# A change to a kernel

A Trainium2 kernel in raw Bass. Each change is traced through the code before it is run; then its result is given, and at the end why.

## The inputs

From the reference program:

~~~python
D_MODEL = 1024
BATCH = 1
SEQ = 256
DEPTH = 2
DEC_BATCH = 8
DEC_SEQ = 4
PAST_LEN = 2048
PAGE_SIZE = 128
D_MIX = 2 * D_MODEL
D_POOL = D_MIX // 4
POOL_WINDOWS = (2, 4, 8, 16)
POOL_GROUPS = len(POOL_WINDOWS)
POOL_GROUP = D_POOL // POOL_GROUPS
POOL_BUF = max(POOL_WINDOWS) - 1
D_SSM = D_MIX - D_POOL
HEAD_DIM = 64
N_HEADS = D_SSM // HEAD_DIM
N_GROUPS = 4
HEADS_PER_GROUP = N_HEADS // N_GROUPS
D_STATE = 128
CONV_W = 4
CHUNK = 128
D_XBC = D_SSM + 2 * N_GROUPS * D_STATE
D_IN_PROJ = D_POOL + D_SSM + D_XBC + N_HEADS
D_FF = 2816
N_EXPERTS = 8
TOP_K = 2
D_FF_EXPERT = 2816
N_DENSE = (DEPTH + 1) // 2
N_MOE = DEPTH // 2
ALPHA = (2.0 * DEPTH) ** 0.25
BETA = (8.0 * DEPTH) ** -0.25
LN_EPS = 1e-5
RMS_EPS = 1e-6
kernel_name = "pool_ssd_hybrid_decode_step"
~~~

The reference program's inputs, by name, type and shape:

~~~text
x_prompt: float32 [1, 256, 1024]
x_sample: float32 [8, 4, 1024]
state_pool: float32 [2, 8, 15, 512]
state_conv: float32 [2, 8, 3, 2560]
state_ssm: float32 [2, 8, 24, 64, 128]
w_in: float32 [2, 1024, 4632]
conv_w: float32 [2, 4, 2560]
conv_b: float32 [2, 2560]
dt_bias: float32 [2, 24]
A_log: float32 [2, 24]
D_skip: float32 [2, 24]
ssm_norm_w: float32 [2, 1536]
pool_w: float32 [2, 4, 128, 128]
pool_scale: float32 [2, 512]
w_out: float32 [2, 2048, 1024]
ln1_g: float32 [2, 1024]
ln1_b: float32 [2, 1024]
ln2_g: float32 [2, 1024]
ln2_b: float32 [2, 1024]
ffn_w_gate: float32 [1, 1024, 2816]
ffn_w_up: float32 [1, 1024, 2816]
ffn_w_down: float32 [1, 2816, 1024]
router_w: float32 [1, 1024, 8]
router_b: float32 [1, 8]
moe_w_gate: float32 [1, 8, 1024, 2816]
moe_w_up: float32 [1, 8, 1024, 2816]
moe_w_down: float32 [1, 8, 2816, 1024]
~~~

## The kernel

This version passes the check below. Parts that the changes do not touch are left out, as marked.

~~~python
from contextlib import ExitStack
import numpy as np
import concourse.bass as bass
from concourse import mybir
F32 = mybir.dt.float32
F32R = mybir.dt.float32r
I32 = mybir.dt.int32
ALU = mybir.AluOpType
ACT = mybir.ActivationFunctionType
AX = mybir.AxisListType
P = 128
D = 1024
SEQ = 256
NB, DL = 8, 4
NS = NB * DL
T = SEQ + NS
KD = D // P
D_POOL, D_SSM, N_STATE, N_GRP, NH, HD = 512, 1536, 128, 4, 24, 64
D_XBC = D_SSM + 2 * N_GRP * N_STATE
D_IN = D_POOL + D_SSM + D_XBC + NH
CW = 4
HIST = CW - 1
PB = 15
WINDOWS = (2, 4, 8, 16)
D_FF = 2816
NE = 8
DEPTH = 2
ALPHA = (2.0 * DEPTH) ** 0.25
LN_EPS, RMS_EPS = 1e-5, 1e-6
XT = D_XBC // P
ST = D_SSM // P
GT = ST // N_GRP
MT = (D_POOL + D_SSM) // P
FT = D_FF // P
HG = NH // N_GRP
CSEG = HIST + DL
CLINE = HIST + SEQ + NB * CSEG + 1
CS0 = HIST + SEQ
COUT = CLINE - 1 - HIST
PSEG = PB + DL
PLINE = PB + SEQ + NB * PSEG
PS0 = PB + SEQ
UNIT = 2048
RING = 3
AHEAD = 2
FFN_SET = 3 * [0, 1, 0] + [1, 0]
U_WIN, U_WOUT, U_GU, U_DN = 18, 8, 22, 11
L_BASE = (0, U_WIN + U_WOUT + U_GU + U_DN)
TILE_BANKS = 6
SCAT = (0, 1, 2, 3, 4, 7)
U_MOE = L_BASE[1] + U_WIN + U_WOUT
FCH = [(c * 512, min(512, D_FF - c * 512)) for c in range(6)]
def expert_units():
    out = []
    def down(c):
        f0, w = FCH[c]
        if w == 512:
            out.extend([("d", c, 0), ("d", c, 1)])
        else:
            out.append(("d", c, 2))
    for c, (f0, w) in enumerate(FCH):
        for kind in "gu":
            if w == 512:
                out.extend([(kind, c, 0), (kind, c, 1)])
            else:
                out.append((kind, c, 2))
        if c:
            down(c - 1)
    down(len(FCH) - 1)
    return out
EXPERT = expert_units()
U_EXP = len(EXPERT)
assert U_EXP % RING == 0
C_ID, C_TRI, C_TRI2, C_ONES, C_BLK2, C_STRI, C_IOTA = (i * P for i in range(7))
C_REV = 7 * P
C_INVC = C_REV + NE
C_BM = C_INVC + 4 * 16
C_VAL = C_BM + NB
C_N = C_VAL + 3
# ... lines 80 to 97 left out
R_CW, R_CB, R_NW, R_PS, R_A = 0, CW * XT, CW * XT + XT, CW * XT + XT + ST, CW * XT + XT + ST + N_GRP
R_L1G, R_L1B, R_L2G, R_L2B, R_B = 0, KD, 2 * KD, 3 * KD, 4 * KD
class Unit:
    def __init__(self, k, it=0, per=0):
        assert per % RING == 0
        self.slot = k % RING
        self.n = k + per * it if per else k
        self.round = k // RING + (per // RING) * it if per else k // RING
    @property
    def multiplied(self):
        return self.n + RING + 1
class Count:
    def __init__(self, sem):
        self.sem, self.n, self.it, self.per = sem, 0, 0, 0
    def value(self):
        return self.n + self.per * self.it if self.per else self.n
    def loop(self, it, per, times):
        return _Loop(self, it, per, times)
class _Loop:
    def __init__(self, count, it, per, times):
        self.c, self.new, self.times = count, (it, per), times
    def __enter__(self):
        c = self.c
        self.start = c.n
        c.it, c.per = self.new
        return c
    def __exit__(self, *error):
        c = self.c
        if error[0] is None:
            assert c.n - self.start == self.new[1], (c.n - self.start, self.new[1])
        c.n = self.start + self.new[1] * self.times
        c.it, c.per = 0, 0
class Order:
    def __init__(self, engine, sem):
        self.engine, self.own, self.last = engine, Count(sem), None
    def did(self, ins, event=None):
        c = event or self.own
        ins.then_inc(c.sem, 1)
        c.n += 1
        self.last = c
        return ins
    def sync(self):
        self.engine.wait_ge(self.last.sem, self.last.value())
def trunk(nc, x_prompt, x_sample, state_pool, state_conv, state_ssm, w_in, conv_w, conv_b, dt_bias, A_log, D_skip,
# ... lines 142 to 144 left out
    with ExitStack() as ctx:
        base = -(-nc.sbuf_base // 64) * 64
        end = nc.sbuf_usable_end
        def at(name, shape, offset, dt=F32):
            size = 4 * int(np.prod(shape[1:]))
            assert offset % 32 == 0, name
            assert base + offset + size <= end, (name, base + offset + size, end)
            return nc.alloc_sbuf_tensor_at(name, shape, dt, offset=base + offset)
        sems = {}
        def sem(name):
            if name not in sems:
                sems[name] = ctx.enter_context(nc.semaphore(name))
            return sems[name]
        class Memory:
            def __init__(self, o):
                self.o = o
            def take(self, name, shape, dt=F32):
                t = at(name, shape, self.o, dt)
                self.o += -(-4 * int(np.prod(shape[1:])) // 32) * 32
                return t
# ... lines 165 to 194 left out
        zer = m.take("zer", [P, T], F32R)
        arena = m.o
        def ar(o):
            return Memory(arena + o)
# ... lines 199 to 252 left out
        xtokh = m.take("xtokh", [P, 3, D], F32R)
        xtokl = m.take("xtokl", [P, 3, D], F32R)
        acc = m.take("acc", [P, 3, D])
        xgh = m.take("xgh", [P, KD, P], F32R)
        xgl = m.take("xgl", [P, KD, P], F32R)
        pick = m.take("pick", [P, 3, P], F32R)
        back = m.take("back", [P, 3 * P], F32R)
        gsl = [m.take(f"gsl{i}", [P, 512]) for i in range(2)]
        hex_ = [m.take(f"hex{i}", [P, 512]) for i in range(2)]
        assert True
        hTh = [m.take(f"hTh{i}", [P, 4, P], F32R) for i in range(2)]
        hTl = [m.take(f"hTl{i}", [P, 4, P], F32R) for i in range(2)]
        yf = m.take("yf", [P, D])
        yh = m.take("yh", [P, D], F32R)
        yl = m.take("yl", [P, D], F32R)
        gbc = m.take("gbc", [P, D])
        bbc = m.take("bbc", [P, D])
        gslot = m.take("gslot", [P, 8])
        rt = {n: m.take("rt_" + n, [P, 3, NE]) for n in ("lg", "c1", "oh1", "lg2", "c2", "oh2", "G", "M", "t")}
        posm = m.take("posm", [P, 3, NE])
        r3 = {n: m.take("r3_" + n, [P, 8]) for n in ("v1", "r1", "v2", "r2", "d", "e", "g1", "g2", "st0", "st1", "mv", "rs")}
        cnti = m.take("cnti", [P, 8], I32)
        stat = m.take("stat", [P, 12])
        bank = [ctx.enter_context(nc.psum_tensor(f"bank{i}", [P, 512], F32)) for i in range(8)]
# ... lines 277 to 282 left out
        iota = cst[:, C_IOTA:C_IOTA + P]
        def csamples(line, k0=0, n=DL):
            return line.rearrange("p (b k) -> p b k", k=CSEG)[:, :, k0:k0 + n]
        def by_sample(ap):
            return ap.rearrange("p (b k) -> p b k", k=DL)
# ... lines 288 to 290 left out
        used = sem("used")
        def split_hi(act, u):
            act.wait_ge(landed[u.slot], 16 * u.round + 16)
            act.wait_ge(used, u.n + 1)
            nc.scalar.copy(hi[u.slot][:, :], raw[u.slot][:, :]).then_inc(hi_done, 1)
        def split_lo(dve, u):
            dve.wait_ge(hi_done, u.n + 1)
            nc.vector.tensor_tensor(lo[u.slot][:, :], raw[u.slot][:, :], hi[u.slot][:, :].bitcast(F32),
                                    ALU.subtract).then_inc(split_done, 1)
        def three(out, wh, wl, mh, ml, start, stop):
            nc.tensor.matmul(out, wh, mh, start=start, stop=False, skip_group_check=True)
            nc.tensor.matmul(out, wh, ml, start=False, stop=False, skip_group_check=True)
            return nc.tensor.matmul(out, wl, mh, start=False, stop=stop, skip_group_check=True)
        def three_t(out, xh_, xl_, wh, wl, start, stop):
            nc.tensor.matmul(out, xh_, wh, start=start, stop=False, skip_group_check=True)
            nc.tensor.matmul(out, xl_, wh, start=False, stop=False, skip_group_check=True)
            return nc.tensor.matmul(out, xh_, wl, start=False, stop=stop, skip_group_check=True)
        def zero(out, n, m_=P):
            nc.tensor.matmul(out, zer[:, 0:m_], zer[:, 0:n], start=True, stop=False, skip_group_check=True)
        def add(out, a, b, stop=False):
            return nc.tensor.matmul(out, a, b, start=False, stop=stop, skip_group_check=True)
        def view(t, w):
            return t[:, :].rearrange("p (k c) -> p k c", c=w)
# ... lines 314 to 321 left out
        XCOL = D_POOL + D_SSM
        NL = 3 + DEPTH * 12 + 3
# ... lines 324 to 328 left out
            def first(out, src):
                nonlocal loads
                sp.dma_start(out, src).then_inc(q, 16)
                loads += 1
# ... lines 333 to 351 left out
            def load(u, w, src):
                sp.wait_ge(split_done, u.n + 1)
                sp.dma_start(view(raw[u.slot], w), src).then_inc(landed[u.slot], 16)
# ... lines 355 to 420 left out
        def tile_out(l, n):
            return TILE_BANKS + 2 * U_WIN * l + n
# ... lines 423 to 445 left out
                pool.wait_ge(sem("tile_out"), tile_out(l, XT))
# ... lines 447 to 452 left out
                pool.wait_ge(sem("tile_out"), tile_out(l, XT + N_GRP))
# ... lines 454 to 512 left out
        def _(act):
            A = nc.scalar
            ev = Order(act, sem("act_did"))
            C = {}
            def did(ins, name=None):
                if name is None:
                    return ev.did(ins)
                if name not in C:
                    C[name] = Count(sem(name))
                return ev.did(ins, C[name])
            for name, n in (("tile_out", TILE_BANKS), ("yf_done", 2)):
                A.sem_inc(sem(name), n)
                C[name] = Count(sem(name))
                C[name].n = n
# ... lines 527 to 540 left out
            for l in range(DEPTH):
# ... lines 542 to 557 left out
                def conv_in(u, j, c):
                    act.wait_ge(used, u.multiplied)
                    for h in range(2):
                        o = bank[2 * j + h]
                        cc = bass.ds(c + h, 1)
                        did(A.copy(xpad[:, cc, HIST:HIST + SEQ], o[:, 0:SEQ]))
                        did(A.copy(xpad[:, cc, CS0:CS0 + NB * CSEG].rearrange(
                            "p a (b k) -> p (a b) k", k=CSEG)[:, :, HIST:CSEG], by_sample(o[:, SEQ:T])), "tile_out")
                with act.Fori(0, 3) as i:
                    with C["tile_out"].loop(i, 6, 3), ev.own.loop(i, 6, 3):
# ... lines 568 to 580 left out
                                   by_sample(o[:, SEQ:T])), "tile_out")
                with act.Fori(0, 2) as i:
                    with C["tile_out"].loop(i, 6, 2):
# ... lines 584 to 588 left out
                                                 ACT.Silu), "tile_out")
# ... lines 590 to 660 left out
                def norm(v):
                    act.wait_ge(sem("ln_cent"), v + 1)
                    for h in range(2):
                        did(A.activation(lsq[:, 4 * h:4 * h + 4, :], res[:, 4 * h:4 * h + 4, :], ACT.Square), "ln_sq")
                    act.wait_ge(sem("ln_var"), v + 1)
                    did(A.activation(lnt[:, 0, :], lnt[:, 0, :], ACT.Sqrt), "ln_sqrt")
                    off = R_L2B if v % 2 else R_L1B
                    for d in range(KD):
                        act.wait_ge(sem("ln_scaled"), KD * v + d + 1)
                        bias = par_b[l][:, off + d:off + d + 1]
                        did(A.activation(xT[:, d, :], res[:, d, :], ACT.Identity, bias=bias))
                        did(A.activation(xh[:, d, :], res[:, d, :], ACT.Identity, bias=bias), "x_done")
                norm(2 * l)
                b += U_WOUT
                if l == 0:
                    def silus(up, s):
                        act.wait_ge(used, up.n + RING)
                        did(A.activation(sg[s][:, 0, :], bank[4 * s][:, 0:T], ACT.Silu))
                        did(A.activation(sg[s][:, 1, :], bank[4 * s + 1][:, 0:T], ACT.Silu), "silu_done")
                    def upper(s, f, nth):
                        act.wait_ge(sem("hf_done"), nth + 2)
                        did(A.copy(hh[:, f, :], hf[s][:, :, :]), "hh_done")
                    with act.Fori(0, 3) as i:
# ... lines 684 to 708 left out
                    did(A.mul(acc[0:n, a, 512 * h:512 * h + 512], o, ALPHA), "acc_begun")
            act.wait_ge(sem("rt_diff"), 1)
            did(A.activation(r3["e"][:, 0:3], r3["d"][:, 0:3], ACT.Exp), "rt_exp")
            def item(it, b, e, per):
                def unit(j):
                    return Unit(b + j, e, per)
                for h in range(2):
                    act.wait_ge(sem("xg_mm"), 4 * it + h + 1)
                    did(A.copy(xgh[:, 4 * h:4 * h + 4, :], bank[h][:, :].rearrange("p (k s) -> p k s", k=4)),
                        "xgh_done")
                act.wait_ge(sem("back_mm"), 2 * it + 1)
                did(A.copy(back[:, 0:T], bank[4][:, 0:T]), "back_done")
                act.wait_ge(sem("back_mm"), 2 * it + 2)
                did(A.copy(gslot[:, 0:1], bank[7][:, 0:1]), "back_done")
                def turned(c):
                    n = FCH[c][1] // P
                    act.wait_ge(sem("hT_mm"), 6 * it + c + 1)
                    did(A.copy(hTh[c % 2][:, 0:n, :], bank[4][:, 0:P * n].rearrange("p (f s) -> p f s", s=P)),
                        "hTh_done")
                for j in range(U_EXP):
                    split_hi(act, unit(j + AHEAD))
                    kind, c, h = EXPERT[j]
                    if kind == "g" and h:
                        act.wait_ge(used, unit(j).multiplied)
                        w = FCH[c][1]
                        did(A.activation(gsl[c % 2][:, 0:w], bank[c % 2][:, 0:w], ACT.Silu), "gate_done")
                        if c:
                            turned(c - 1)
                    if (kind, c, h) == ("d", 4, 0):
                        turned(5)
                act.wait_ge(used, unit(U_EXP - 1).multiplied)
                for h in range(2):
                    did(A.activation(yf[:, 512 * h:512 * h + 512], bank[5 + h][:, :], ACT.Copy,
                                     scale=gslot[:, 0:1]), "yf_done")
                ev.sync()
                did(A.copy(yh[:, :], yf[:, :]), "yh_done")
            def items(base):
                names = dict(xgh_done=2, back_done=2, hTh_done=6, gate_done=6, yf_done=2, yh_done=1)
                with act.Fori(0, NE) as e:
                    with ExitStack() as loops:
                        for name, per in names.items():
                            loops.enter_context(C.setdefault(name, Count(sem(name))).loop(e, per, NE))
                        item(e + base, U_MOE + base * U_EXP, e, U_EXP)
                ev.sync()
            items(0)
            act.wait_ge(sem("count_ready"), 1)
            over = act.value_load(cnti[0:1, 0:1], min_val=0, max_val=T)
# ... lines 756 to 763 left out
        def _(dve):
            V = nc.vector
            ev = Order(dve, sem("dve_did"))
            C = {}
            def did(ins, name=None):
                if name is None:
                    return ev.did(ins)
                if name not in C:
                    C[name] = Count(sem(name))
                return ev.did(ins, C[name])
            def loop(it, times, **names):
                stack = ExitStack()
                for name, per in names.items():
                    stack.enter_context(C.setdefault(name, Count(sem(name))).loop(it, per, times))
                return stack
            V.sem_inc(split_done, RING)
            for name, n in (("hf_done", 1), ("hl_done", 1), ("acc_added", 6)):
                V.sem_inc(sem(name), n)
                C[name] = Count(sem(name))
                C[name].n = n
# ... lines 784 to 788 left out
            for l in range(DEPTH):
# ... lines 790 to 794 left out
                def conv_tile(c, cc, nth):
                    dve.wait_ge(sem("tile_out"), tile_out(l, nth + 1))
                    did(V.tensor_scalar(conv[:, c, 0:COUT], xpad[:, c, 0:COUT], pa[:, cc(R_CW)], pa[:, cc(R_CB)],
                                        ALU.mult, ALU.add))
                    for k in range(1, CW):
                        ev.sync()
                        did(V.scalar_tensor_tensor(conv[:, c, 0:COUT], xpad[:, c, k:k + COUT],
                                                   pa[:, cc(R_CW + XT * k)], conv[:, c, 0:COUT], ALU.mult, ALU.add),
                            "conv_done" if k == CW - 1 else None)
# ... lines 804 to 818 left out
                dve.wait_ge(sem("tile_out"), tile_out(l, XT + N_GRP))
# ... lines 820 to 994 left out
                    def low(d):
                        dve.wait_ge(sem("x_done"), KD * (v + 1) + d + 1)
                        did(V.tensor_tensor(xl[:, d, :], xT[:, d, :], xh[:, d, :].bitcast(F32), ALU.subtract),
                            "x_ready")
# ... lines 999 to 1006 left out
                    def product(up, s, nth):
                        dve.wait_ge(used, up.multiplied)
                        dve.wait_ge(sem("hl_done"), nth + 1)
                        for h in range(2):
                            did(V.tensor_tensor(hf[s][:, h, :], sg[s][:, h, :], bank[4 * s + 2 + h][:, 0:T],
                                                ALU.mult), "hf_done" if h else None)
                    def lower(s, f, nth):
                        dve.wait_ge(sem("hh_done"), nth + 1)
                        did(V.tensor_tensor(hl[:, f, :], hf[s][:, :, :], hh[:, f, :].bitcast(F32), ALU.subtract),
                            "hl_done")
# ... lines 1017 to 1037 left out
            R = {k: t[:, :, :] for k, t in rt.items()}
            def col(name):
                return r3[name][:, 0:3]
            def wide(name):
                return r3[name][:, 0:3].unsqueeze(2).to_broadcast([P, 3, NE])
# ... lines 1043 to 1072 left out
            did(V.tensor_tensor(R["G"], R["oh2"], wide("g2"), ALU.mult))
            ev.sync()
            did(V.tensor_tensor(R["G"], R["G"], R["t"], ALU.add))
            did(V.tensor_tensor(R["M"], R["oh1"], R["oh2"], ALU.add))
            ev.sync()
            did(V.tensor_tensor(R["M"], R["M"], cst[:, C_VAL:C_VAL + 3].unsqueeze(2).to_broadcast([P, 3, NE]),
                                ALU.mult), "marks_ready")
            dve.wait_ge(sem("pos_mm"), 1)
            did(V.scalar_tensor_tensor(posm[:, :, :], bank[7][:, 0:3 * NE].rearrange("p (a e) -> p a e", a=3), 1.0,
                                       R["M"], ALU.add, ALU.mult))
            did(V.tensor_reduce(r3["r1"][:, 3:4], bank[7][:, 64:64 + NE], AX.X, ALU.max))
            ev.sync()
            did(V.tensor_scalar(posm[:, :, :], posm[:, :, :], -1.0, None, ALU.add))
            did(V.tensor_copy(cnti[:, 0:1], r3["r1"][:, 3:4]), "count_ready")
            for a in range(3):
                n = P if a < 2 else NS
                for h in range(2):
                    dve.wait_ge(sem("xtokh_done"), 2 * a + h + 1)
                    w = slice(512 * h, 512 * h + 512)
                    did(V.tensor_tensor(xtokl[0:n, a, w], bank[2 * a + h][0:n, :], xtokh[0:n, a, w].bitcast(F32),
                                        ALU.subtract), "xtokl_done")
            did(V.memset(back[:, T:3 * P].bitcast(F32), 0.0), "xtokl_done")
            ev.sync()
            def item(it, b, e, per):
                def unit(j):
                    return Unit(b + j, e, per)
                for a in range(3):
                    did(V.tensor_scalar(pick[:, a, :], iota, posm[:, a, bass.ds(e, 1)], None, ALU.is_equal),
                        "pick_ready")
                for h in range(2):
                    dve.wait_ge(sem("xg_mm"), 4 * it + 3 + h)
                    did(V.tensor_copy(xgl[:, 4 * h:4 * h + 4, :], bank[2 + h][:, :].rearrange("p (k s) -> p k s", k=4)),
                        "xgl_done")
                def turned(c):
                    n = FCH[c][1] // P
                    dve.wait_ge(sem("hTh_done"), 6 * it + c + 1)
                    did(V.tensor_tensor(hTl[c % 2][:, 0:n, :], bank[4][:, 0:P * n].rearrange("p (f s) -> p f s", s=P),
                                        hTh[c % 2][:, 0:n, :].bitcast(F32), ALU.subtract), "hTl_done")
                for j in range(U_EXP):
                    split_lo(dve, unit(j + AHEAD))
                    kind, c, h = EXPERT[j]
                    if kind == "g" and h and c:
                        turned(c - 1)
                    if kind == "u" and h:
                        w = FCH[c][1]
                        dve.wait_ge(used, unit(j).multiplied)
                        dve.wait_ge(sem("gate_done"), 6 * it + c + 1)
                        if c >= 2:
                            dve.wait_ge(sem("hT_mm"), 6 * it + c - 1)
                        did(V.tensor_tensor(hex_[c % 2][:, 0:w], gsl[c % 2][:, 0:w], bank[2 + c % 2][:, 0:w],
                                            ALU.mult), "h_ready")
                    if (kind, c, h) == ("d", 4, 0):
                        turned(5)
                dve.wait_ge(sem("yh_done"), it + 1)
                did(V.tensor_tensor(yl[:, :], yf[:, :], yh[:, :].bitcast(F32), ALU.subtract), "yl_done")
                for a in range(3):
                    n = P if a < 2 else NS
                    for h in range(2):
                        dve.wait_ge(sem("scat_mm"), 6 * it + 2 * a + h + 1)
                        w = slice(512 * h, 512 * h + 512)
                        did(V.tensor_tensor(acc[0:n, a, w], acc[0:n, a, w], bank[SCAT[2 * a + h]][0:n, :], ALU.add),
                            "acc_added")
                ev.sync()
            def items(base):
                with dve.Fori(0, NE) as e:
                    with loop(e, NE, pick_ready=3, xgl_done=2, hTl_done=6, h_ready=6, yl_done=1, acc_added=6):
                        item(e + base, U_MOE + base * U_EXP, e, U_EXP)
            dve.wait_ge(sem("acc_begun"), 6)
            items(0)
            over = dve.value_load(cnti[0:1, 0:1], min_val=0, max_val=T)
            with dve.If(over > P):
                for r in range(2):
                    did(V.tensor_scalar(posm[:, :, :], posm[:, :, :], -float(P), None, ALU.add), "posm_next")
                    ev.sync()
                    items(NE * (r + 1))
            dve.wait_ge(sem("ln_bc"), 32)
            for a in range(3):
                n = P if a < 2 else NS
# ... lines 1151 to 1168 left out
        def _(pe):
            M = nc.tensor
            def mm(out, a, b_, start=True, stop=True):
                return M.matmul(out, a, b_, start=start, stop=stop, skip_group_check=True)
            def turn(out, in_, k=P):
                return M.transpose(out, in_, ident[0:k, 0:k])
            M.sem_inc(used, RING)
# ... lines 1176 to 1187 left out
            for l in range(DEPTH):
# ... lines 1189 to 1199 left out
                def columns(u, j, free):
                    pe.wait_ge(split_done, u.n + RING + 1)
                    free()
                    for h in range(2):
                        for k in range(KD):
                            wh = view(hi[u.slot], 256)[:, k, P * h:P * h + P]
                            wl = view(lo[u.slot], 256)[:, k, P * h:P * h + P]
                            last = three(bank[j + h][:, 0:T], wh, wl, xh[:, k, :], xl[:, k, :], k == 0, k == KD - 1)
                    last.then_inc(used, 1)
# ... lines 1209 to 1211 left out
                                lambda: pe.wait_ge(sem("tile_out"), tile_out(l, 6 * i + 2 * j - 4)))
# ... lines 1213 to 1220 left out
                pe.wait_ge(sem("tile_out"), tile_out(l, 2 * U_WIN))
# ... lines 1222 to 1278 left out
                    def sums(g):
                        if g >= 2:
                            pe.wait_ge(sem("seg_ready"), 4 * q + g - 1)
                        for x in range(HG):
                            o = bank[2 * (g % 2) + x // 4][:, n * (x % 4):n * (x % 4) + n]
                            s_ = selc[:, HG * g + x:HG * g + x + 1].to_broadcast([NH, P])
                            mm(o, s_, cumTh[:, w], True, False)
                            last = mm(o, s_, cumTl[:, w], False, True)
                        last.then_inc(sem("bc_mm"), 1)
                    def inside(g):
                        k = 4 * q + g
                        pe.wait_ge(sem("decay_masked"), k + 1)
                        pe.wait_ge(sem("y_diag"), k)
                        for x in range(HG):
                            h = HG * g + x
                            last = mm(bank[5][HD * (x % 2):HD * (x % 2) + HD, n * (x // 2):n * (x // 2) + n],
                                      xdt[0:n, HD * h:HD * h + HD], dec[g % 2][0:n, x, 0:n])
                        last.then_inc(sem("ydiag_mm"), 1)
# ... lines 1297 to 1346 left out
                def rows(u, mh, ml, k0, start, stop):
                    pe.wait_ge(split_done, u.n + RING + 1)
                    for kk in range(2):
                        for d in range(KD):
                            wh = view(hi[u.slot], D)[:, kk, P * d:P * d + P]
                            wl = view(lo[u.slot], D)[:, kk, P * d:P * d + P]
                            kx = bass.ds(k0 + kk, 1) if not isinstance(k0, int) else slice(k0 + kk, k0 + kk + 1)
                            last = three(bank[d][:, 0:T], wh, wl, mh[:, kx, :], ml[:, kx, :],
                                         start and kk == 0, stop and kk == 1)
                    last.then_inc(used, 1)
# ... lines 1357 to 1362 left out
                def norm(v):
                    for d in range(KD):
                        pe.wait_ge(sem("ln_res"), KD * v + d + 1)
                        last = mm(bank[0][:, 0:T], ones, res[:, d, :], d == 0, d == KD - 1)
                    last.then_inc(sem("ln_mean"), 1)
                    for d in range(KD):
                        pe.wait_ge(sem("ln_sq"), 2 * v + d // 4 + 1)
                        last = mm(bank[1][:, 0:T], ones, lsq[:, d, :], d == 0, d == KD - 1)
                    last.then_inc(sem("ln_varmm"), 1)
                    pe.wait_ge(sem("x_ready"), KD * (v + 2))
                norm(2 * l)
                if l == 0:
                    def pair(un, s, need):
                        pe.wait_ge(sem("hf_done"), need)
                        for x in range(2):
                            columns(un(x), 4 * s + 2 * x, lambda: None)
# ... lines 1379 to 1383 left out
                    b += U_GU
                    pe.wait_ge(sem("hl_done"), 12)
                    for d in range(KD):
                        zero(bank[d][:, 0:T], T)
# ... lines 1388 to 1414 left out
            last.then_inc(sem("pos_mm"), 1)
            pe.wait_ge(sem("xtokl_done"), 7)
            pe.wait_ge(sem("acc_begun"), 6)
            pe.wait_ge(sem("count_ready"), 1)
            def item(it, b, e, per):
                def unit(j):
                    return Unit(b + j, e, per)
                pe.wait_ge(sem("pick_ready"), 3 * it + 3)
                pe.wait_ge(sem("acc_added"), 6 * it + 6)
                for half, x in enumerate((xtokh, xtokl)):
                    for h in range(2):
                        for k in range(4 * h, 4 * h + 4):
                            for a in range(3):
                                n = P if a < 2 else NS
                                last = mm(bank[2 * half + h][:, P * (k % 4):P * (k % 4) + P],
                                          x[0:n, a, P * k:P * k + P], pick[0:n, a, :], a == 0, a == 2)
                        last.then_inc(sem("xg_mm"), 1)
                for a in range(3):
                    n = P if a < 2 else NS
                    last = turn(bank[4][:, P * a:P * a + n], pick[0:n, a, :].bitcast(F32), n)
                last.then_inc(sem("back_mm"), 1)
                for a in range(3):
                    last = mm(bank[7][:, 0:1], pick[:, a, :].bitcast(F32), rt["G"][:, a, bass.ds(e, 1)], a == 0,
                              a == 2)
                last.then_inc(sem("back_mm"), 1)
                pe.wait_ge(sem("xgh_done"), 2 * it + 2)
                pe.wait_ge(sem("xgl_done"), 2 * it + 2)
                def turns(c):
                    pe.wait_ge(sem("h_ready"), 6 * it + c + 1)
                    if c:
                        pe.wait_ge(sem("hTl_done"), 6 * it + c)
                    else:
                        pe.wait_ge(sem("back_done"), 2 * it + 2)
                    for f in range(FCH[c][1] // P):
                        last = turn(bank[4][:, P * f:P * f + P], hex_[c % 2][:, P * f:P * f + P])
                    last.then_inc(sem("hT_mm"), 1)
                for j in range(U_EXP):
# ... lines 1452 to 1455 left out
                    if kind in "gu":
                        if kind == "g" and c >= 2 and h != 1:
                            pe.wait_ge(sem("h_ready"), 6 * it + c - 1)
                        o = bank[c % 2 + (0 if kind == "g" else 2)][:, 0:w]
                        ks = range(4 * h, 4 * h + 4) if h < 2 else range(KD)
# ... lines 1461 to 1463 left out
                    else:
                        if h != 1:
                            pe.wait_ge(sem("hTl_done"), 6 * it + c + 1)
                        if c == 0 and h == 0:
                            pe.wait_ge(sem("yf_done"), 2 * it + 2)
                        nf = w // P
                        for y_ in ((h,) if h < 2 else (0, 1)):
                            vw = 512 if h < 2 else D
                            x0 = 0 if h < 2 else 512 * y_
                            for f in range(nf):
                                last = three_t(bank[5 + y_][:, :], hTh[c % 2][:, f, :], hTl[c % 2][:, f, :],
                                               view(hi[u.slot], vw)[:, f, x0:x0 + 512],
                                               view(lo[u.slot], vw)[:, f, x0:x0 + 512],
                                               c == 0 and f == 0, c == 5 and f == nf - 1)
                    last.then_inc(used, 1)
                    if kind == "g" and h and c:
                        turns(c - 1)
                    if (kind, c, h) == ("d", 4, 0):
                        turns(5)
                pe.wait_ge(sem("yl_done"), it + 1)
                for a in range(3):
                    for h in range(2):
                        o = bank[SCAT[2 * a + h]]
                        w = slice(512 * h, 512 * h + 512)
                        mm(o[:, :], back[:, P * a:P * a + P], yh[:, w], True, False)
                        mm(o[:, :], back[:, P * a:P * a + P], yl[:, w], False, True).then_inc(sem("scat_mm"), 1)
            def items(base):
                with pe.Fori(0, NE) as e:
                    item(e + base, U_MOE + base * U_EXP, e, U_EXP)
            items(0)
            over = pe.value_load(cnti[0:1, 0:1], min_val=0, max_val=T)
            with pe.If(over > P):
                for r in range(2):
                    items(NE * (r + 1))
_INS = ['x_prompt', 'x_sample', 'state_pool', 'state_conv', 'state_ssm', 'w_in', 'conv_w', 'conv_b', 'dt_bias',
        'A_log', 'D_skip', 'ssm_norm_w', 'pool_w', 'pool_scale', 'w_out', 'ln1_g', 'ln1_b', 'ln2_g', 'ln2_b',
        'ffn_w_gate', 'ffn_w_up', 'ffn_w_down', 'router_w', 'router_b', 'moe_w_gate', 'moe_w_up', 'moe_w_down']
_OUTS = [(1, SEQ, D), (NB, DL, D), (DEPTH, 1, PB, D_POOL), (DEPTH, 1, HIST, D_XBC), (DEPTH, 1, NH, HD, N_STATE),
         (DEPTH, NB, PB, D_POOL), (DEPTH, NB, HIST, D_XBC), (DEPTH, NB, NH, HD, N_STATE)]
def kernel(**inputs):
# ... lines 1504 to 1507 left out
    for name in _INS + ["consts"]:
        a = shape_constants() if name == "consts" else np.ascontiguousarray(inputs[name])
        arrays[f"in_{name}_dram"] = a
        args.append(nc.dram_tensor(f"in_{name}_dram", a.shape, mybir.dt.from_np(a.dtype), kind="ExternalInput").ap())
    for i, shape in enumerate(_OUTS):
        args.append(nc.dram_tensor(f"out_{i}_dram", shape, F32, kind="ExternalOutput").ap())
# ... lines 1514 to 1517 left out
~~~

## The check

Each version is built for the chip and then run in the instruction-level simulator with its race detector on. The run must end, and the outputs must be finite and agree with the reference within bounds. A version can fail by a data race, a semaphore race, a deadlock, NaN or inf, wrong values, a read of memory that it has not written, or a refusal by the build. The simulator fills memory that was never written with NaN and refuses most reads of bytes that still belong to an earlier tile.

## Change 1, to the kernel above

~~~diff
--- before.py
+++ after.py
@@ -47,7 +47,7 @@
 U_WIN, U_WOUT, U_GU, U_DN = 18, 8, 22, 11
 L_BASE = (0, U_WIN + U_WOUT + U_GU + U_DN)
 TILE_BANKS = 6
-SCAT = (0, 1, 2, 3, 4, 7)
+TAIL = (7, 1, 3, 4, 7, 1)
 U_MOE = L_BASE[1] + U_WIN + U_WOUT
 FCH = [(c * 512, min(512, D_FF - c * 512)) for c in range(6)]
 def expert_units():
@@ -70,6 +70,11 @@
     return out
 EXPERT = expert_units()
 U_EXP = len(EXPERT)
+J_OUT = 1
+J_SCATTER = 2
+J_BACK = 10
+J_PICK = 12
+J_GATHER = EXPERT.index(("u", 5, 2))
 assert U_EXP % RING == 0
 C_ID, C_TRI, C_TRI2, C_ONES, C_BLK2, C_STRI, C_IOTA = (i * P for i in range(7))
 C_REV = 7 * P
@@ -259,17 +264,15 @@
         back = m.take("back", [P, 3 * P], F32R)
         gsl = [m.take(f"gsl{i}", [P, 512]) for i in range(2)]
         hex_ = [m.take(f"hex{i}", [P, 512]) for i in range(2)]
-        assert True
         hTh = [m.take(f"hTh{i}", [P, 4, P], F32R) for i in range(2)]
         hTl = [m.take(f"hTl{i}", [P, 4, P], F32R) for i in range(2)]
-        yf = m.take("yf", [P, D])
         yh = m.take("yh", [P, D], F32R)
         yl = m.take("yl", [P, D], F32R)
         gbc = m.take("gbc", [P, D])
         bbc = m.take("bbc", [P, D])
         gslot = m.take("gslot", [P, 8])
         rt = {n: m.take("rt_" + n, [P, 3, NE]) for n in ("lg", "c1", "oh1", "lg2", "c2", "oh2", "G", "M", "t")}
-        posm = m.take("posm", [P, 3, NE])
+        posm = m.take("posm", [P, 3, NE + 1])
         r3 = {n: m.take("r3_" + n, [P, 8]) for n in ("v1", "r1", "v2", "r2", "d", "e", "g1", "g2", "st0", "st1", "mv", "rs")}
         cnti = m.take("cnti", [P, 8], I32)
         stat = m.take("stat", [P, 12])
@@ -520,7 +523,7 @@
                 if name not in C:
                     C[name] = Count(sem(name))
                 return ev.did(ins, C[name])
-            for name, n in (("tile_out", TILE_BANKS), ("yf_done", 2)):
+            for name, n in (("tile_out", TILE_BANKS),):
                 A.sem_inc(sem(name), n)
                 C[name] = Count(sem(name))
                 C[name].n = n
@@ -709,17 +712,19 @@
                     did(A.mul(acc[0:n, a, 512 * h:512 * h + 512], o, ALPHA), "acc_begun")
             act.wait_ge(sem("rt_diff"), 1)
             did(A.activation(r3["e"][:, 0:3], r3["d"][:, 0:3], ACT.Exp), "rt_exp")
+            def gathered(it):
+                for h in range(2):
+                    act.wait_ge(sem("xg_mm"), 2 * it + h + 1)
+                    did(A.copy(xgh[:, 4 * h:4 * h + 4, :], bank[2 * h][:, :].rearrange("p (k s) -> p k s", k=4)),
+                        "xgh_done")
+            def outputs(last):
+                act.wait_ge(used, last)
+                for h in range(2):
+                    did(A.activation(yh[:, 512 * h:512 * h + 512], bank[5 + h][:, :], ACT.Copy,
+                                     scale=gslot[:, 0:1]), "yh_done")
             def item(it, b, e, per):
                 def unit(j):
                     return Unit(b + j, e, per)
-                for h in range(2):
-                    act.wait_ge(sem("xg_mm"), 4 * it + h + 1)
-                    did(A.copy(xgh[:, 4 * h:4 * h + 4, :], bank[h][:, :].rearrange("p (k s) -> p k s", k=4)),
-                        "xgh_done")
-                act.wait_ge(sem("back_mm"), 2 * it + 1)
-                did(A.copy(back[:, 0:T], bank[4][:, 0:T]), "back_done")
-                act.wait_ge(sem("back_mm"), 2 * it + 2)
-                did(A.copy(gslot[:, 0:1], bank[7][:, 0:1]), "back_done")
                 def turned(c):
                     n = FCH[c][1] // P
                     act.wait_ge(sem("hT_mm"), 6 * it + c + 1)
@@ -728,28 +733,31 @@
                 for j in range(U_EXP):
                     split_hi(act, unit(j + AHEAD))
                     kind, c, h = EXPERT[j]
+                    if j == J_OUT:
+                        outputs(unit(0).multiplied)
                     if kind == "g" and h:
                         act.wait_ge(used, unit(j).multiplied)
                         w = FCH[c][1]
                         did(A.activation(gsl[c % 2][:, 0:w], bank[c % 2][:, 0:w], ACT.Silu), "gate_done")
                         if c:
                             turned(c - 1)
+                    if j == J_BACK:
+                        act.wait_ge(sem("back_mm"), it + 1)
+                        did(A.copy(back[:, 0:T], bank[7][:, 0:T]), "back_done")
+                        did(A.copy(gslot[:, 0:1], bank[7][:, T:T + 1]), "back_done")
+                    if j == J_GATHER + 1:
+                        gathered(it + 1)
                     if (kind, c, h) == ("d", 4, 0):
                         turned(5)
-                act.wait_ge(used, unit(U_EXP - 1).multiplied)
-                for h in range(2):
-                    did(A.activation(yf[:, 512 * h:512 * h + 512], bank[5 + h][:, :], ACT.Copy,
-                                     scale=gslot[:, 0:1]), "yf_done")
-                ev.sync()
-                did(A.copy(yh[:, :], yf[:, :]), "yh_done")
             def items(base):
-                names = dict(xgh_done=2, back_done=2, hTh_done=6, gate_done=6, yf_done=2, yh_done=1)
+                names = dict(xgh_done=2, back_done=2, hTh_done=6, gate_done=6, yh_done=2)
                 with act.Fori(0, NE) as e:
                     with ExitStack() as loops:
                         for name, per in names.items():
                             loops.enter_context(C.setdefault(name, Count(sem(name))).loop(e, per, NE))
                         item(e + base, U_MOE + base * U_EXP, e, U_EXP)
-                ev.sync()
+                outputs(Unit(U_MOE + (base + NE) * U_EXP - 1).multiplied)
+            gathered(0)
             items(0)
             act.wait_ge(sem("count_ready"), 1)
             over = act.value_load(cnti[0:1, 0:1], min_val=0, max_val=T)
@@ -777,7 +785,7 @@
                     stack.enter_context(C.setdefault(name, Count(sem(name))).loop(it, per, times))
                 return stack
             V.sem_inc(split_done, RING)
-            for name, n in (("hf_done", 1), ("hl_done", 1), ("acc_added", 6)):
+            for name, n in (("hf_done", 1), ("hl_done", 1), ("acc_added", 1)):
                 V.sem_inc(sem(name), n)
                 C[name] = Count(sem(name))
                 C[name].n = n
@@ -1078,11 +1086,13 @@
             did(V.tensor_tensor(R["M"], R["M"], cst[:, C_VAL:C_VAL + 3].unsqueeze(2).to_broadcast([P, 3, NE]),
                                 ALU.mult), "marks_ready")
             dve.wait_ge(sem("pos_mm"), 1)
-            did(V.scalar_tensor_tensor(posm[:, :, :], bank[7][:, 0:3 * NE].rearrange("p (a e) -> p a e", a=3), 1.0,
+            did(V.scalar_tensor_tensor(posm[:, :, 0:NE], bank[7][:, 0:3 * NE].rearrange("p (a e) -> p a e", a=3), 1.0,
                                        R["M"], ALU.add, ALU.mult))
             did(V.tensor_reduce(r3["r1"][:, 3:4], bank[7][:, 64:64 + NE], AX.X, ALU.max))
             ev.sync()
-            did(V.tensor_scalar(posm[:, :, :], posm[:, :, :], -1.0, None, ALU.add))
+            did(V.tensor_scalar(posm[:, :, NE:NE + 1], posm[:, :, 0:1], -1.0 - P, None, ALU.add))
+            ev.sync()
+            did(V.tensor_scalar(posm[:, :, 0:NE], posm[:, :, 0:NE], -1.0, None, ALU.add))
             did(V.tensor_copy(cnti[:, 0:1], r3["r1"][:, 3:4]), "count_ready")
             for a in range(3):
                 n = P if a < 2 else NS
@@ -1091,18 +1101,32 @@
                     w = slice(512 * h, 512 * h + 512)
                     did(V.tensor_tensor(xtokl[0:n, a, w], bank[2 * a + h][0:n, :], xtokh[0:n, a, w].bitcast(F32),
                                         ALU.subtract), "xtokl_done")
-            did(V.memset(back[:, T:3 * P].bitcast(F32), 0.0), "xtokl_done")
+            did(V.memset(gslot[:, :], 0.0))
+            did(V.memset(back[:, :].bitcast(F32), 0.0), "xtokl_done")
             ev.sync()
-            def item(it, b, e, per):
+            def choose(e):
+                for a in range(3):
+                    did(V.tensor_scalar(pick[:, a, :], iota, posm[:, a, e], None, ALU.is_equal), "pick_ready")
+            def gathered(it):
+                for h in range(2):
+                    dve.wait_ge(sem("xgh_done"), 2 * it + h + 1)
+                    did(V.tensor_tensor(xgl[:, 4 * h:4 * h + 4, :], bank[2 * h][:, :].rearrange("p (k s) -> p k s", k=4),
+                                        xgh[:, 4 * h:4 * h + 4, :].bitcast(F32), ALU.subtract), "xgl_done")
+            def outputs(s):
+                for h in range(2):
+                    dve.wait_ge(sem("yh_done"), 2 * s + h + 1)
+                    w = slice(512 * h, 512 * h + 512)
+                    did(V.scalar_tensor_tensor(yl[:, w], bank[5 + h][:, :], gslot[:, 0:1], yh[:, w].bitcast(F32),
+                                               ALU.mult, ALU.subtract), "yl_done")
+            def scattered(s, r, o):
+                a, h = r // 2, r % 2
+                n = P if a < 2 else NS
+                w = slice(512 * h, 512 * h + 512)
+                dve.wait_ge(sem("scat_mm"), 6 * s + r + 1)
+                did(V.tensor_tensor(acc[0:n, a, w], acc[0:n, a, w], o[0:n, :], ALU.add), "acc_added")
+            def item(it, s, b, e, per):
                 def unit(j):
                     return Unit(b + j, e, per)
-                for a in range(3):
-                    did(V.tensor_scalar(pick[:, a, :], iota, posm[:, a, bass.ds(e, 1)], None, ALU.is_equal),
-                        "pick_ready")
-                for h in range(2):
-                    dve.wait_ge(sem("xg_mm"), 4 * it + 3 + h)
-                    did(V.tensor_copy(xgl[:, 4 * h:4 * h + 4, :], bank[2 + h][:, :].rearrange("p (k s) -> p k s", k=4)),
-                        "xgl_done")
                 def turned(c):
                     n = FCH[c][1] // P
                     dve.wait_ge(sem("hTh_done"), 6 * it + c + 1)
@@ -1111,6 +1135,13 @@
                 for j in range(U_EXP):
                     split_lo(dve, unit(j + AHEAD))
                     kind, c, h = EXPERT[j]
+                    if j == J_OUT:
+                        outputs(s)
+                    if j == J_PICK:
+                        dve.wait_ge(sem("back_mm"), it + 1)
+                        choose(bass.ds(e + 1, 1))
+                    if j == J_GATHER + 1:
+                        gathered(it + 1)
                     if kind == "g" and h and c:
                         turned(c - 1)
                     if kind == "u" and h:
@@ -1123,28 +1154,27 @@
                                             ALU.mult), "h_ready")
                     if (kind, c, h) == ("d", 4, 0):
                         turned(5)
-                dve.wait_ge(sem("yh_done"), it + 1)
-                did(V.tensor_tensor(yl[:, :], yf[:, :], yh[:, :].bitcast(F32), ALU.subtract), "yl_done")
-                for a in range(3):
-                    n = P if a < 2 else NS
-                    for h in range(2):
-                        dve.wait_ge(sem("scat_mm"), 6 * it + 2 * a + h + 1)
-                        w = slice(512 * h, 512 * h + 512)
-                        did(V.tensor_tensor(acc[0:n, a, w], acc[0:n, a, w], bank[SCAT[2 * a + h]][0:n, :], ALU.add),
-                            "acc_added")
-                ev.sync()
-            def items(base):
+                    if J_SCATTER <= j < J_SCATTER + 6:
+                        scattered(s, j - J_SCATTER, bank[7])
+            def items(base, r):
                 with dve.Fori(0, NE) as e:
-                    with loop(e, NE, pick_ready=3, xgl_done=2, hTl_done=6, h_ready=6, yl_done=1, acc_added=6):
-                        item(e + base, U_MOE + base * U_EXP, e, U_EXP)
+                    with loop(e, NE, pick_ready=3, xgl_done=2, hTl_done=6, h_ready=6, yl_done=2, acc_added=6):
+                        item(e + base, e + base + r, U_MOE + base * U_EXP, e, U_EXP)
+                s = base + NE + r
+                outputs(s)
+                for k in range(6):
+                    scattered(s, k, bank[TAIL[k]])
+                ev.sync()
+            choose(slice(0, 1))
+            gathered(0)
             dve.wait_ge(sem("acc_begun"), 6)
-            items(0)
+            items(0, 0)
             over = dve.value_load(cnti[0:1, 0:1], min_val=0, max_val=T)
             with dve.If(over > P):
                 for r in range(2):
                     did(V.tensor_scalar(posm[:, :, :], posm[:, :, :], -float(P), None, ALU.add), "posm_next")
                     ev.sync()
-                    items(NE * (r + 1))
+                    items(NE * (r + 1), r + 1)
             dve.wait_ge(sem("ln_bc"), 32)
             for a in range(3):
                 n = P if a < 2 else NS
@@ -1416,35 +1446,34 @@
             pe.wait_ge(sem("xtokl_done"), 7)
             pe.wait_ge(sem("acc_begun"), 6)
             pe.wait_ge(sem("count_ready"), 1)
-            def item(it, b, e, per):
+            def gather(it):
+                pe.wait_ge(sem("pick_ready"), 3 * it + 3)
+                for h in range(2):
+                    for k in range(4 * h, 4 * h + 4):
+                        for a in range(3):
+                            n = P if a < 2 else NS
+                            for x in (xtokh, xtokl):
+                                last = mm(bank[2 * h][:, P * (k % 4):P * (k % 4) + P], x[0:n, a, P * k:P * k + P],
+                                          pick[0:n, a, :], a == 0 and x is xtokh, a == 2 and x is xtokl)
+                    last.then_inc(sem("xg_mm"), 1)
+            def scatter(s, r, o):
+                a, h = r // 2, r % 2
+                w = slice(512 * h, 512 * h + 512)
+                mm(o[:, :], back[:, P * a:P * a + P], yh[:, w], True, False)
+                mm(o[:, :], back[:, P * a:P * a + P], yl[:, w], False, True).then_inc(sem("scat_mm"), 1)
+            def clear_outputs():
+                for h in range(2):
+                    for w in range(2):
+                        mm(bank[5 + h][:, 256 * w:256 * w + 256], zer[:, 0:P], zer[:, 0:256])
+            def item(it, s, b, e, per):
                 def unit(j):
                     return Unit(b + j, e, per)
-                pe.wait_ge(sem("pick_ready"), 3 * it + 3)
-                pe.wait_ge(sem("acc_added"), 6 * it + 6)
-                for half, x in enumerate((xtokh, xtokl)):
-                    for h in range(2):
-                        for k in range(4 * h, 4 * h + 4):
-                            for a in range(3):
-                                n = P if a < 2 else NS
-                                last = mm(bank[2 * half + h][:, P * (k % 4):P * (k % 4) + P],
-                                          x[0:n, a, P * k:P * k + P], pick[0:n, a, :], a == 0, a == 2)
-                        last.then_inc(sem("xg_mm"), 1)
-                for a in range(3):
-                    n = P if a < 2 else NS
-                    last = turn(bank[4][:, P * a:P * a + n], pick[0:n, a, :].bitcast(F32), n)
-                last.then_inc(sem("back_mm"), 1)
-                for a in range(3):
-                    last = mm(bank[7][:, 0:1], pick[:, a, :].bitcast(F32), rt["G"][:, a, bass.ds(e, 1)], a == 0,
-                              a == 2)
-                last.then_inc(sem("back_mm"), 1)
                 pe.wait_ge(sem("xgh_done"), 2 * it + 2)
                 pe.wait_ge(sem("xgl_done"), 2 * it + 2)
                 def turns(c):
                     pe.wait_ge(sem("h_ready"), 6 * it + c + 1)
                     if c:
                         pe.wait_ge(sem("hTl_done"), 6 * it + c)
-                    else:
-                        pe.wait_ge(sem("back_done"), 2 * it + 2)
                     for f in range(FCH[c][1] // P):
                         last = turn(bank[4][:, P * f:P * f + P], hex_[c % 2][:, P * f:P * f + P])
                     last.then_inc(sem("hT_mm"), 1)
@@ -1464,8 +1493,6 @@
                     else:
                         if h != 1:
                             pe.wait_ge(sem("hTl_done"), 6 * it + c + 1)
-                        if c == 0 and h == 0:
-                            pe.wait_ge(sem("yf_done"), 2 * it + 2)
                         nf = w // P
                         for y_ in ((h,) if h < 2 else (0, 1)):
                             vw = 512 if h < 2 else D
@@ -1480,21 +1507,40 @@
                         turns(c - 1)
                     if (kind, c, h) == ("d", 4, 0):
                         turns(5)
-                pe.wait_ge(sem("yl_done"), it + 1)
-                for a in range(3):
-                    for h in range(2):
-                        o = bank[SCAT[2 * a + h]]
-                        w = slice(512 * h, 512 * h + 512)
-                        mm(o[:, :], back[:, P * a:P * a + P], yh[:, w], True, False)
-                        mm(o[:, :], back[:, P * a:P * a + P], yl[:, w], False, True).then_inc(sem("scat_mm"), 1)
-            def items(base):
+                    if J_SCATTER <= j < J_SCATTER + 6:
+                        r = j - J_SCATTER
+                        if r == 0:
+                            pe.wait_ge(sem("yl_done"), 2 * s + 2)
+                        pe.wait_ge(sem("acc_added"), 6 * s + r + 1)
+                        scatter(s, r, bank[7])
+                    if j == J_BACK:
+                        pe.wait_ge(sem("acc_added"), 6 * s + 7)
+                        for a in range(3):
+                            n = P if a < 2 else NS
+                            turn(bank[7][:, P * a:P * a + n], pick[0:n, a, :].bitcast(F32), n)
+                        for a in range(3):
+                            last = mm(bank[7][:, T:T + 1], pick[:, a, :].bitcast(F32), rt["G"][:, a, bass.ds(e, 1)],
+                                      a == 0, a == 2)
+                        last.then_inc(sem("back_mm"), 1)
+                    if j == J_GATHER:
+                        pe.wait_ge(sem("h_ready"), 6 * it + 5)
+                        gather(it + 1)
+            def items(base, r):
                 with pe.Fori(0, NE) as e:
-                    item(e + base, U_MOE + base * U_EXP, e, U_EXP)
-            items(0)
+                    item(e + base, e + base + r, U_MOE + base * U_EXP, e, U_EXP)
+                s = base + NE + r
+                pe.wait_ge(sem("yl_done"), 2 * s + 2)
+                for k in range(6):
+                    pe.wait_ge(sem("acc_added"), 6 * s + max(k - 4, -1) + 2)
+                    scatter(s, k, bank[TAIL[k]])
+            gather(0)
+            clear_outputs()
+            items(0, 0)
             over = pe.value_load(cnti[0:1, 0:1], min_val=0, max_val=T)
             with pe.If(over > P):
                 for r in range(2):
-                    items(NE * (r + 1))
+                    clear_outputs()
+                    items(NE * (r + 1), r + 1)
 _INS = ['x_prompt', 'x_sample', 'state_pool', 'state_conv', 'state_ssm', 'w_in', 'conv_w', 'conv_b', 'dt_bias',
         'A_log', 'D_skip', 'ssm_norm_w', 'pool_w', 'pool_scale', 'w_out', 'ln1_g', 'ln1_b', 'ln2_g', 'ln2_b',
         'ffn_w_gate', 'ffn_w_up', 'ffn_w_down', 'router_w', 'router_b', 'moe_w_gate', 'moe_w_up', 'moe_w_down']
~~~

### Trace

1. The hunks in order.
   - `SCAT` becomes `TAIL = (7, 1, 3, 4, 7, 1)`. New J_ constants: OUT 1, SCATTER 2, BACK 10, PICK 12, GATHER by index.
   - `yf` is removed, and `posm` widens to NE+1 columns.
   - The ACT initial count of `yf_done` goes.
   - ACT: `gathered` and `outputs` are split out. `back` and `gslot` copies move to j=10 from bank 7, and a tail `outputs` follows the loop.
   - DVE: `acc_added` starts at 1, `posm` gains column NE, and `gslot` and all of `back` are memset. `choose`, `gathered`, `outputs` and `scattered` move inside the unit loop, with a tail.
   - PE: gather uses banks 0 and 2, scatter uses bank 7, and `clear_outputs` zeroes banks 5 and 6. The `back_done` and `yf_done` waits go, and a tail is added.

2. Unit numbers. c=0 gives j 0..3 (g,g,u,u). c=1 gives 4..7 and d0 gives 8,9. c=2 starts at 10, with d1 at 14,15. c=3 is 16..19 with d2 at 20,21. c=4 is 22..25 with d3 at 26,27. c=5 has width 256: g at 28, u at 29, d4 at 30,31, d5 at 32. U_EXP is 33 and J_GATHER is 29. Scatters at j=2..7 precede the first down unit at j=8.

3. Does the early gather overwrite banks or operands in use? At j=29, bank 0 last held g4 and bank 2 last held u4. `pe.wait_ge(sem("h_ready"), 6 * it + 5)` covers DVE's product of c=4, which itself waited on `gate_done`, so both banks were read. g5 and u5 use banks 1 and 3. `xgh` and `xgl` are last read by u5 at j=29, ahead of the gather on PE. The Trainium skill's TensorE page says matmuls start and complete in program order, so `xg_mm` implies u5 finished. ACT reads bank `2*h`, and DVE waits `xgh_done` before reading the same bank, so the two never meet in it. The next item waits `xgh_done` and `xgl_done` at 2(it+1)+2, exactly what `gathered(0)` plus it+1 trips supplies. Closed.

4. Gather arithmetic. For each k, `start` is only at a==0 with `xtokh`, and `stop` at a==2 with `xtokl`: six matmuls in one group. Each group ends before the next start in that bank, so clearing the bank's bits loses no open sum. The sum is then split into `xgh` and the difference, whose tensor inputs are one PSUM and one SBUF.

5. `pick` life. `choose(slice(0, 1))` gives `pick_ready` 3 and `gather(0)` needs 3. In item `it`, PE transposes `pick` at j=10 and increments `back_mm` to it+1. DVE waits for that at j=12 before rewriting. `gather(it+1)` needs 3(it+1)+3, which the choice at j=12 supplies. At e=7 the index is 8, inside NE+1. Column 8 is `posm0 - 1 - P`, computed before column 0 is decremented, with `ev.sync()` between. This is the first expert's position in the next round. Each round subtracts P from all nine columns, so item 8 uses p-P and item 16 uses p-2P. Correct.

6. Are banks 5 and 6, `gslot` and `back` defined when item 0 scatters its empty predecessor? `clear_outputs` writes all 512 columns of both banks after PE waited `xtokl_done` 7, `acc_begun` 6 and `count_ready`. The increments to `xtokl_done` remain six plus the memset of `back`. The `gslot` memset precedes that memset on DVE. ACT's first `outputs` waits for unit 0, which PE issues after those waits. So yh and yl are zero and `back` is zero; the first six additions add zero.

7. Output handoff. At j=1 ACT waits `unit(0).multiplied`, meaning all of the previous item's downs are complete. ACT writes yh[h] from bank 5+h, then DVE reads that bank after `yh_done` 2s+h+1. PE at j=2 waits `yl_done` 2s+2, so d0 at j=8 cannot overwrite bank 5 or 6 early. The old `yf_done` protection is thereby replaced. The `scalar_tensor_tensor` has one PSUM tensor, a [P,1] SBUF scalar and one SBUF tensor, all legal.

8. The removed `back_done` wait: can PE scatter a stale `back`? ACT copies `back` and `gslot` at j=10, then produces yh in the next item. PE waits on `yl_done`, DVE on `yh_done`, and ACT's queue is strict FIFO. Does FIFO alone order completion? Later `gate_done` operations follow on ACT, and the passing `norm` already relies on a later `x_done` to publish xT. ACT's own read of `gslot` is likewise separated by many activations and by waits on `used` fed through `gate_done`, `h_ready` and PE. The overwrite at j=10 follows `back_mm`, which follows `acc_added` 6s+7, hence DVE's `outputs` read of `gslot` and all six scatters. Closed both ways.

9. Bank 7 and `acc_added`. With initial 1, scatter r at s=0 needs r+1: r=0 meets 1, r=5 needs 6, and the transposes need 7. At s=4, r=3 needs 28, and 1+24+3 is 28. Each overwrite follows DVE's read of the former scatter. Scatter 0 follows ACT's read of the previous item's `back` data through the yh/yl chain. Transposes fill columns 0..287 and the gate column is 288; its `start` clears bits, not data.

10. Tail. s is 8, then 17, then 26, since each round has nine phases; round 1 begins at e+9. k=0..3 need 6s+1, k=4 needs 6s+2 for bank 7, and k=5 needs 6s+3 for bank 1. Bank 1 was read before `gate_done` c=5, which DVE waits on before its c=5 product; bank 3 before `h_ready` 6it+6 and bank 4 before `hTl_done` 6it+6, both waited on by PE. Banks 0 and 2 keep the next gather. `clear_outputs` in a later round follows `yl_done`.

11. Cycles? At j=5 PE runs `turns(0)` needing DVE's j=3 product, then scatter 3 needing the DVE addition at j=4; DVE at j=5 needs ACT's hTh, which needs the turns already issued. At j=30 PE needs unit 30, split at j=28, before DVE blocks on `xgh_done` or ACT on `xg_mm`. That was issued after unit 29, so no circle forms. At j=10 and 12 the splits precede the waits.

12. Loop counts. ACT: xgh 2, back 2, hTh 6, gate 6, yh 2. DVE: pick 3, xgl 2, hTl 6, h_ready 6, yl 2, acc 6. All match the asserted numbers. Left-out lines could name `yf` or `SCAT`; nothing printed does.

13. Forecast: a pass. The riskiest access is the scatter's read of `back` without `back_done`; the line closing it is `pe.wait_ge(sem("yl_done"), 2 * s + 2)`, through `yh_done`. The remaining doubt is in unseen lines and in how the detector treats order within ACT.

Verdict before the run: it passes the check (chance of passing: 86 in 100).

### Result

The version passed the check.

## Why change 1 passed

A near version failed with a data race:

~~~text
RaceCondition: Single-core race (core 0)
WRITE(posm_174) without proper synchronization with prior op READ(posm_174) which is DVE instruction #833, but this WRITE is only synchronized with DVE instructions through #832.
Prior Instruction I-6036 : DVE TensorScalarPtr wait:S[dve_did]>=469 out=[dt.float32@posm_174_set+8:[[27, 128], [9, 3]]] in=[dt.float32@posm_174_set:[[27, 128], [9, 3]], -129] op0=AluOpType.add reverse0=False op1=AluOpType.bypass reverse1=False apply_transpose=False is_tensor_scalar_addr=False is_scalar_tensor_tensor=False is_tensor_tensor_scan=False negate_second_output=False  update:S[dve_did]++1
[cut]
~~~

From that version to this one:

~~~diff
--- before.py
+++ after.py
@@ -744,5 +744,5 @@
                     if j == J_BACK:
                         act.wait_ge(sem("back_mm"), it + 1)
-                        did(A.copy(back[:, 0:T], bank[7][:, 0:T]))
+                        did(A.copy(back[:, 0:T], bank[7][:, 0:T]), "back_done")
                         did(A.copy(gslot[:, 0:1], bank[7][:, T:T + 1]), "back_done")
                     if j == J_GATHER + 1:
@@ -751,7 +751,7 @@
                         turned(5)
             def items(base):
-                names = dict(xgh_done=2, back_done=1, hTh_done=6, gate_done=6, yh_done=2)
+                names = dict(xgh_done=2, back_done=2, hTh_done=6, gate_done=6, yh_done=2)
                 with act.Fori(0, NE) as e:
-                    with ev.own.loop(e, 1, NE), ExitStack() as loops:
+                    with ExitStack() as loops:
                         for name, per in names.items():
                             loops.enter_context(C.setdefault(name, Count(sem(name))).loop(e, per, NE))
@@ -1092,4 +1092,5 @@
             ev.sync()
             did(V.tensor_scalar(posm[:, :, NE:NE + 1], posm[:, :, 0:1], -1.0 - P, None, ALU.add))
+            ev.sync()
             did(V.tensor_scalar(posm[:, :, 0:NE], posm[:, :, 0:NE], -1.0, None, ALU.add))
             did(V.tensor_copy(cnti[:, 0:1], r3["r1"][:, 3:4]), "count_ready")
@@ -1172,5 +1173,5 @@
             with dve.If(over > P):
                 for r in range(2):
-                    did(V.tensor_scalar(posm[:, :, :], posm[:, :, :], -float(P), None, ALU.add))
+                    did(V.tensor_scalar(posm[:, :, :], posm[:, :, :], -float(P), None, ALU.add), "posm_next")
                     ev.sync()
                     items(NE * (r + 1), r + 1)
~~~

The weakest place is column `NE` of `posm`. The added `tensor_scalar` reads `posm[:, :, 0:1]` and writes `posm[:, :, NE:NE + 1]`; the next DVE instruction decrements `posm[:, :, 0:NE]` in place, overwriting what was just read. Between them stands `ev.sync()`, a wait on the semaphore that the first instruction increments.

The near version lacks that line. The other lines that differ name increments (`back_done`, `posm_next`) or drop a loop over ACT's own count, and none of them lies between the read and the decrement. Its message names a WRITE of `posm_174` against a prior READ by DVE instruction #833, with the write synchronized only through #832. The prior instruction printed, I-6036, adds -129, which is `-1.0 - P`, and writes at offset 8, column `NE`; so the read is the one of column 0. The write's own instruction is cut, but the next one on DVE, the in-place decrement, is the printed write of `posm` that has no wait after that read.

The deciding rule comes from the message: for this checker, program order on DVE does not order a write after an earlier read. The Trainium skill's VectorE page measures a same-engine read after a write as unsafe without a wait; it states nothing of this write after a read, so harm on a chip is not shown.

The early `pick` is safe too: DVE waits for `back_mm` at it+1 before rewriting it, and `gather(it + 1)` waits for `pick_ready` at 3(it+1)+3.

The trace in hindsight. The forecast was right. Step 5 decided it on the place that the near run broke: it set the column-8 write before the decrement "with `ev.sync()` between". Recounted: 33 units, `J_GATHER` 29, threshold 28 at s=4 and r=3, and tail phases 8, 17 and 26 all agree with the code. Step 13 ranked the scatter's read of `back` as riskiest, whereas the near version failed at `posm`. Step 8 rested partly on an analogy with `norm` for publishing an earlier ACT write through a later increment; the pass shows that the checker accepts it here, not that a chip does. Whether the extra rounds ran is not shown, so their counts rest on the code alone.

To carry over. When a value is saved into a spare column just before its source is updated in place on the same engine, check for a wait on the saving instruction between the two; here the checker demands it for a write after a read.
